# A change to a kernel

A Trainium2 kernel in Tile. Each change is traced through the code before it is run; then its result is given, and at the end why.

## The inputs

From the reference program:

~~~python
D_MODEL = 1024
BATCH = 1
SEQ = 256
DEPTH = 1
GRID_W = 64
N_MEM = 256
EPS = 1e-6
ATT_HEADS = 8
ATT_KV_HEADS = 2
ATT_HEAD_DIM = 64
ATT_WIDTH = ATT_HEADS * ATT_HEAD_DIM
KV_WIDTH = ATT_KV_HEADS * ATT_HEAD_DIM
ROPE_THETA = 10000.0
Q_BLOCK = 128
SGU_GROUPS = 4
SGU_WIDTH = 512
SGU_GROUP_CH = SGU_WIDTH // SGU_GROUPS
SGU_CHUNK = 128
IN_COLS = ATT_WIDTH + 2 * KV_WIDTH + 2 * SGU_WIDTH + 2 * D_MODEL
X_HEADS = 4
X_HEAD_DIM = 128
X_WIDTH = X_HEADS * X_HEAD_DIM
N_GROUPS = 4
EXPERTS_PER_GROUP = 4
N_EXPERTS = N_GROUPS * EXPERTS_PER_GROUP
TOP_K = 2
D_EXPERT = 512
DEPTH_2 = 2
N_MIXERS = 4
HEADS_PER_GROUP = 4
GROUP_WIDTH = D_MODEL // N_MIXERS
HD = GROUP_WIDTH // HEADS_PER_GROUP
MIX_WIDTH = N_MIXERS * GROUP_WIDTH
NSA_HEADS = HEADS_PER_GROUP
NSA_CMP_LEN = 32
NSA_CMP_STRIDE = 16
NSA_CMP_HIDDEN = 4 * HD
NSA_SEL_LEN = 64
NSA_TOPK = 16
NSA_WINDOW = 512
DIFF_HEADS = HEADS_PER_GROUP
DIFF_QK_DIM = HD // 2
DIFF_V_DIM = HD
GLA_HEADS = HEADS_PER_GROUP
HG_DK = HD
def setup_inputs(seed=0):
    out = dict(first_inputs(seed))
    for name, value in second_inputs(seed + 1).items():
        if name != "x":
            out[name + "_2"] = value
    return out
def setup_inputs(seed=0):
    import zlib
    import numpy as np
    out = dict(_drawn_inputs(seed))
    spreads = {}
    factors = {'nsa_qk_gain_2': 3.591,
     'diff_qk_gain_2': 3.562,
     'gla_norm_2': 2.947,
     'hgrn_norm_2': 3.634,
     'ple_norm_2': 19.249,
     'diff_lambda_2': 2.776,
     'diff_norm_2': 4.055}
    for name, (base, spread) in spreads.items():
        noise = np.random.default_rng([zlib.crc32(name.encode()), seed]).standard_normal(out[name].shape)
        drawn = base * np.exp(spread * noise) if base else spread * noise
        out[name] = __import__('jax').numpy.asarray(drawn.astype(out[name].dtype))
    for name, factor in factors.items():
        out[name] = (out[name] * factor).astype(out[name].dtype)
    return out
~~~

## The kernel

This version passes the check below. Parts that the changes do not touch are left out, as marked.

~~~python
import math
from contextlib import ExitStack, contextmanager
from functools import partial
from types import SimpleNamespace
import numpy as np
import concourse.bass as bass
import concourse.tile as tile
from concourse import mybir
from concourse._compat import with_exitstack
F32 = mybir.dt.float32
F32R = mybir.dt.float32r
BF16 = mybir.dt.bfloat16
I32 = mybir.dt.int32
# ... lines 14 to 16 left out
AX = mybir.AxisListType
PSUM = bass.MemoryType.PSUM
S = 256
# ... lines 20 to 25 left out
def _rows(w, rows):
    k, n = w.shape
    return w.reshape(k // (128 * rows), rows, 128, n).transpose(0, 2, 1, 3)
def _gcol(g):
    return g.reshape(-1, 128).T
def _constants():
    f = np.float32
    r = np.arange(128)
    c = {}
    c["ident"] = np.eye(128, dtype=f)
    c["fold32"] = np.eye(32, dtype=f)[r % 32]
    ones = np.concatenate([r[:, None] < r[None, :], np.ones((128, 128), bool)], 1)
    c["before"] = np.where(ones, np.uint16(0x3F80), np.uint16(0)).view(f)
    c["uincl"] = (r[:, None] <= r[None, :]).astype(f)
# ... lines 40 to 46 stand in the diff
        m = same & ((r[:, None] // lv) % 2 == 0) & ((r[None, :] // lv) % 2 == 1)
        c[f"lev{lv}"] = m.astype(f)[:, (r // lv) % 2 == 1]
    rows = S // 64
    row_ids = np.repeat(np.arange(rows), 64).astype(f)
    col_ids = np.tile(np.arange(64), rows).astype(f)
    inv = (f(10000.0) ** (-np.arange(16, dtype=f) / f(16))).astype(f)
    ang = np.concatenate([row_ids[:, None] * inv, col_ids[:, None] * inv], -1).astype(f)
    cc, ss = np.cos(ang), np.sin(ang)
    c["cos"] = np.repeat(cc, 2, 1).reshape(2, 128, 64).transpose(1, 0, 2).reshape(128, 128)
    sg = np.stack([-ss, ss], -1).reshape(S, 64)
    c["sin"] = sg.reshape(2, 128, 64).transpose(1, 0, 2).reshape(128, 128)
    n = np.arange(15)
    ok = (n[None, :] * 16 + 31) <= np.arange(S)[:, None]
    okp = np.zeros((2, 128, 16), f)
    okp[:, :, :15] = ok.reshape(2, 128, 15)
    c["cmpok"] = okp.transpose(1, 0, 2).reshape(128, 32)
    bb = np.full((2, 128, 16), NEG, f)
    bb[:, :, :15] = np.where(ok, f(0), f(NEG)).reshape(2, 128, 15)
# ... lines 65 to 84 left out
_ORDER1 = (
    "mn ck0 ck1 cv0 cv1 xn q0 q1 q2 tb ro v0 v1 ln u0 u1 tq h0 h1 g0 h2 h3 g1 h4 h5 g2 h6 h7 g3 s0 s1 "
# ... lines 87 to 91 left out
MIX1 = dict(t8=3, t4=5, g8=2, e4=4, early=("rows", "qk", "sq", "w_sT", "v", "k_z", "g8", "e4", "tmp2"))
MIX2 = dict(t8=3, g3=3, g2=2, f4=2, qn=1, early=("at", "g3", "ld", "zg", "zh", "gqt", "gkt", "gb", "k2", "vsw", "nk_t", "nq_t", "hid", "cbl", "hv", "sm"))
_QPERM = np.concatenate([np.arange(h * 64, h * 64 + 64) for p in range(4) for h in (p, p + 4)])
def _layout(i):
    a = {}
    cat = np.concatenate
    a["x"] = i["x"].reshape(2, 128, D).transpose(1, 0, 2)
    a["mem"] = i["mem"].reshape(2, 128, D).transpose(1, 0, 2)
    a["consts"] = cat([np.asarray(v, np.float32) for v in _CONSTS.values()], 1)
# ... lines 101 to 108 left out
    q, k, v, su, sv, ga, gb = np.split(w, [512, 640, 768, 1280, 1792, 2816], axis=1)
# ... lines 110 to 118 left out
    gu = np.stack([i["w_gate"][0], i["w_up"][0]], 1).reshape(16, 2, 2, 4, 128, 512)
    a["w_gu1"] = gu.transpose(0, 1, 2, 4, 3, 5)
    a["w_d1"] = i["w_down"][0].reshape(16, 4, 128, 2, 512).transpose(0, 3, 2, 1, 4)
    for l in range(2):
        off = np.cumsum([0] + _IN2)
        w = i["w_in_2"][l]
        (nq, kc, vc, ks, vs, kw, vw, ng, dq, dk, dv, gq, gk, gv, glr, gog, rq, rf, ri, rog) = (
            w[:, a0:a1] for a0, a1 in zip(off[:-1], off[1:]))
# ... lines 127 to 133 left out
        a[f"gc_{l}"] = np.stack([np.tile(g[0], 2), np.tile(g[2], 2), np.tile(g[3], 2), np.tile(g[1], 2),
                                 np.tile(dg[0], 4), np.tile(dg[1], 4)], 1)
        a[f"norms_{l}"] = cat([np.tile(i["diff_norm_2"][l], 4), np.tile(i["gla_norm_2"][l], 4),
                               np.tile(i["hgrn_norm_2"][l], 4)]).reshape(1, -1)
# ... lines 138 to 147 left out
    gu = np.stack([i["moe_w_gate_2"][0], i["moe_w_up_2"][0]], 1).reshape(8, 2, 2, 4, 128, 7, 512)
    a["w_gu2"] = gu.transpose(0, 5, 1, 2, 4, 3, 6)
    a["w_d2"] = i["moe_w_down_2"][0].reshape(8, 7, 2, 2, 128, D).transpose(0, 1, 2, 4, 3, 5)
    a["lb"] = i["hgrn_lb_logits_2"].reshape(1, 512)
    return {k: np.ascontiguousarray(v) for k, v in a.items()}
# ... lines 153 to 161 left out
        self.early, self.first, self.rest = early, first, rest
    def tile(self, shape, dt, name, tag=None, **k):
        return (self.first if (tag or name) in self.early else self.rest).tile(shape, dt, name=name, tag=tag or name, **k)
class _Prog:
    def __init__(self, ctx, tc, io, dump):
        self.tc, self.nc, self.io, self.dump_to = tc, tc.nc, io, dump
# ... lines 168 to 174 left out
        self.ahead, self.once = [], []
        self.rs_ins = None
        self.sp = None
# ... lines 178 to 181 left out
        self.psC = _Banks(*ones)
        self.psD, self.psL = _Banks(pairs[0]), _Banks(pairs[1])
        self.psG = _Banks(ones[0], pairs[2], ones[1], pairs[2])
        self.psS, self.psO = _Banks(pairs[2], pairs[2], ones[0]), _Banks(ones[1])
        self.consts = self.cp.tile([128, _CW], F32, name="consts")
        self.ident = self.c("ident")
        self.x = self.cp.tile([128, 2, D], F32, name="xres")
        self.ss = self.cp.tile([128, 2, 4], F32, name="ss_x")
        self.ss_n, self.gates = 0, []
        self.side = []
# ... lines 192 to 198 left out
        self.mm_ins = None
# ... lines 200 to 203 left out
    def phase(self, name, hl, raw=0, early=(), whole=False, **counts):
        self.counts = counts
        with ExitStack() as ctx:
            pool = lambda n, bufs: ctx.enter_context(self.tc.tile_pool(name=name + n, bufs=bufs))
            first, dead = self.raws, early and pool("_e", 2)
# ... lines 209 to 218 left out
        self.sp = None
    def c(self, name):
        o, w = _COFF[name]
        return self.consts[:, o:o + w]
# ... lines 223 to 226 left out
        return self.sp.tile([128, 2048], dt, name=name, tag="t8", bufs=self.counts["t8"])
# ... lines 228 to 230 left out
        return self.sp.tile(shape, dt, name=name, tag=tag, bufs=self.counts[tag])
    def bank(self, pool, name):
        return pool.take(name)
    def load(self, ap, cols=2048):
        if self.ahead:
            return self.ahead.pop(0)
        if self.turn_of == len(self.raws) and self.once:
            w = self.once.pop(0)
            self.nc.sync.dma_start(w[:, :cols], ap)
            return w
        w = self.raws[self.turn_of % len(self.raws)].tile([128, 2048], F32, name="raw")
        self.turn_of += 1
        self.nc.sync.dma_start(w[:, :cols], ap)
        return w
# ... lines 245 to 260 left out
    def split(self, src):
# ... lines 262 to 268 left out
        lo = nc.vector.tensor_tensor(wl, src, wh.bitcast(F32), op=ALU.subtract)
# ... lines 270 to 273 left out
    def weights(self, ap, kt):
# ... lines 275 to 279 left out
        def at(k, c0=0, c1=cols):
# ... lines 281 to 283 left out
    def later(self, chunks, do):
        self.late.append([chunks, do])
    def run_late(self, whole=False):
        due, self.late = self.late, []
        for n, do in due:
            if whole or n <= 1:
                for ins in do():
                    self.behind((ins,), (self.last_split[0 if ins.ins.engine == mybir.EngineType.Activation else 1],))
            else:
                self.late.append([n - 1, do])
    def behind(self, ins, last):
        for i, to in zip(ins, last):
            if not to:
                continue
            self.tc.add_manual_dep(i.ins, to.ins.name, mybir.DependencyInfo(
                mybir.DependencyClass.NoSync, mybir.DependencyReason.DATA), reason="issue order")
# ... lines 300 to 303 left out
        self.mm_ins = nc.tensor.matmul(out, lhs[0], rhs[0], start=False, stop=last)
    def warm(self, n):
        ps = self.bank(self.psC, "ps_w")
        for _ in range(n):
            ins = self.nc.tensor.matmul(ps, self.still, self.still[:, None, :].to_broadcast([128, 4, 128]), start=True, stop=True)
# ... lines 309 to 315 left out
    def rsqrt(self, dst, src, mul, add, n, pool=False):
# ... lines 317 to 330 left out
    def zero(self, t, to=0.0):
        self.behind((self.nc.gpsimd.memset(t, to),), (self.rs_ins,))
    def squares(self, c, n, ts=(0, 1)):
        w = D // n
        for t in ts:
            ins = self.nc.scalar.activation(self.junk[:, :w], self.x[:, t, c * w:(c + 1) * w], AF.Square,
# ... lines 337 to 343 left out
    def scale_by(self, x, rs):
        nc = self.nc
        xs = self.t8("xs").rearrange("p (t d) -> p t d", t=2)
        for c in range(2):
            sl = slice(c * 512, (c + 1) * 512)
# ... lines 349 to 369 left out
    def split_evac(self, hi, lo, src, scale=None):
        nc = self.nc
        if scale is None:
            return nc.scalar.copy(hi, src), nc.vector.tensor_tensor(lo, src, hi.bitcast(F32), op=ALU.subtract)
        return (nc.scalar.activation(hi, src, AF.Identity, scale=scale),
                nc.vector.scalar_tensor_tensor(lo, src, scale, hi.bitcast(F32), op0=ALU.mult, op1=ALU.subtract))
    def transposed(self, xs, gain, pool=None, tag="t8"):
# ... lines 377 to 379 left out
        for k2 in range(4):
# ... lines 381 to 385 left out
            for k in range(2):
                kk = 2 * k2 + k
                ins = self.split_evac(hi[:, kk], lo[:, kk], ps[:, k], gain[:, kk:kk + 1])
        self.gates, self.tr_ins = [()] * 2 + [ins] * 8, ins
        return hi, lo
    def part_out(self, w, ps, xt, k0, n, g, first, last):
# ... lines 392 to 396 left out
        if last:
            xs = self.x[:, :, g * 256:(g + 1) * 256]
            nc.vector.tensor_tensor(xs, xs, ps, op=ALU.add)
            self.squares(g, 4)
    def turned(self, src, name, pool):
        ps = self.bank(pool, name).rearrange("p (c t) -> p c t", c=2)
        for c in range(2):
            for t in range(2):
                self.nc.tensor.transpose(ps[:, c, t * 128:(t + 1) * 128], src(c, t), self.ident)
        return ps
# ... lines 407 to 410 left out
        nc.vector.tensor_reduce(mx, sc, axis=AX.X, op=ALU.max, negate=True)
# ... lines 412 to 417 left out
        ps = self.turned(lambda c, t: pr[:, t, c * 128:(c + 1) * 128], "ps_p", self.psS)
# ... lines 419 to 422 left out
        nc, io = self.nc, self.io
# ... lines 424 to 631 left out
        steps = dict(mn=mem_norm, xn=norm, ln=unit_norm, tb=tables, ro=rotate, tq=turn_qk, cn=cross_norm)
# ... lines 633 to 644 left out
        nc, io = self.nc, self.io
# ... lines 646 to 649 left out
        nc, io = self.nc, self.io
# ... lines 651 to 659 left out
        lg = self.bank(self.psB, "ps_lg")[:, :2 * n].rearrange("p (t n) -> p t n", t=2)
# ... lines 661 to 669 left out
    def small(self, name, *shape):
        return self.sp.tile([128, *shape], F32, name=name, bufs=1)
    def fill(self, n=1):
        for _ in range(n):
            if self.side:
                self.side.pop(0)()
    def before(self, v):
        nc = self.nc
        m, n = v.shape[1:]
        gt, eq, r = self.small("bf_gt", m, n, n), self.small("bf_eq", m, n, n), self.small("bf_r", m, n)
        sh = [128, m, n, n]
        other, own = v[:, :, None, :].to_broadcast(sh), v[:, :, :, None].to_broadcast(sh)
        lower = self.c("lower").rearrange("p (e o) -> p e o", o=8)[:, None, :n, :n].to_broadcast(sh)
        nc.vector.tensor_tensor(eq, other, own, op=ALU.is_equal)
        nc.vector.tensor_tensor(gt, other, own, op=ALU.is_gt)
        nc.vector.tensor_tensor(eq, eq, lower, op=ALU.mult)
        nc.vector.tensor_tensor(gt, gt, eq, op=ALU.add)
        nc.vector.tensor_reduce(r, gt, axis=AX.X, op=ALU.add)
        return r
# ... lines 689 to 691 left out
        nc.vector.tensor_reduce(m, v, axis=AX.X, op=ALU.max)
# ... lines 693 to 697 left out
        self.nc.vector.tensor_reduce(r, e, axis=AX.X, op=ALU.add)
        self.nc.vector.reciprocal(r, r)
        return r
    def top2(self, v, n, mask):
        nc = self.nc
        e = self.exps("top", v, n)
        nc.vector.tensor_tensor(e, e, mask, op=ALU.mult)
        nc.vector.tensor_tensor(e, e, self.shares("top_s", e, n)[:, :, None].to_broadcast([128, 2, n]), op=ALU.mult)
        return e
    def ranks(self, mask, n):
        nc = self.nc
        ps = self.bank(self.psC, "ps_rk")[:, :2 * n].rearrange("p (t n) -> p t n", t=2)
        before = self.c("before").bitcast(BF16)
# ... lines 711 to 713 left out
        rk = self.small("ranks", 2, n)
# ... lines 715 to 726 left out
        def low(t, c, last=None):
            sl = slice(c * 512, (c + 1) * 512)
            ins = nc.vector.scalar_tensor_tensor(l[:, t, sl], self.x[:, t, sl], rs[:, t:t + 1], h[:, t, sl].bitcast(F32),
                                                 op0=ALU.mult, op1=ALU.subtract)
            self.behind((ins,), (last,))
            return ins
        return (h, l), low, hi
    def gate_splits(self, rows, low, ev):
        self.last_ev = ev[7]
        self.gates = [(rows, low), (rows, ev[0][1]), (rows, ev[2][1]), (ev[1][0], ev[4][1]), (ev[4][0], ev[6][1]), ev[7]]
    def tokens_of(self, mask, n):
        ps = self.bank(self.psC, "ps_ct")[:, :n]
        for t in range(2):
            self.nc.tensor.matmul(ps, self.c("before").bitcast(BF16)[:, 128:], mask[:, t], start=t == 0, stop=t == 1)
        return ps
# ... lines 742 to 744 left out
        nc.vector.tensor_reduce(m, cnt, axis=AX.X, op=ALU.max)
        f = self.sp.tile([128, 1], I32, name="flag", bufs=1)
# ... lines 747 to 751 left out
        nc.vector.scalar_tensor_tensor(over, past[0], past[1], comb, op0=ALU.is_gt, op1=ALU.mult)
        some = nc.values_load(flag[0:1, 0:1])
        raws, self.raws, ahead, self.ahead = self.raws, [r for r in self.raws if r not in (self.base, self.hls[0])], self.ahead, []
# ... lines 755 to 800 left out
        self.raws, self.ahead = raws, ahead
# ... lines 802 to 806 left out
        nc, io = self.nc, self.io
        gain = self.gcols[:, 3]
        rs = self.rstd_x()
        self.once = [self.t8("x_t")]
        ps = self.logits(gain, self.w_r[0], 20, self.once[0])
        lg = self.small("lg", 2, 20)
        for t in range(2):
            nc.vector.scalar_tensor_tensor(lg[:, t], ps[:, t], rs[:, t:t + 1], self.b_r, op0=ALU.mult, op1=ALU.add)
        parts, low, rows = self.split_rows(rs)
        low(0, 0), low(0, 1)
        r = self.before(lg.rearrange("p t (s n) -> p (t s) n", n=4)).rearrange("p (t s) n -> p t s n", t=2)
        sh = [128, 2, 4, 4]
        sel = self.small("sel", 2, 4)
        selb = sel[:, :, :, None].to_broadcast(sh)
        mask = self.sp.tile([128, 2, 16], BF16, name="mask", bufs=1)
        groups = lambda a: a.rearrange("p t (g e) -> p t g e", g=4)
# ... lines 823 to 826 left out
        rk = self.ranks(mask, 16)
# ... lines 828 to 834 left out
        comb = self.small("comb", 2, 16)
# ... lines 836 to 838 left out
        st = {}
        def places(g):
            oh = self.sp.tile([128, 2, 4, 64], F32R, name="oh")
            for t in range(2):
                nc.vector.tensor_tensor(oh[:, t], self.c("slots")[:, None, :64].to_broadcast([128, 4, 64]),
                                        rk[:, t, 4 * g:4 * g + 4, None].to_broadcast([128, 4, 64]), op=ALU.is_equal)
            st["oh", g] = oh
            st["xe", g] = self.t8("xe").rearrange("p (k e s) -> p k e s", k=8, e=4)
        def gather(g, k):
            oh, xe = st["oh", g], st["xe", g]
            ps = self.bank(self.psC if g else self.psG, "ps_ga")[:, :256].rearrange("p (e s) -> p e s", e=4)
            for n, (t, h) in enumerate((t, h) for t in range(2) for h in range(2)):
                nc.tensor.matmul(ps, parts[h][:, t, k * 128:(k + 1) * 128], oh[:, t], start=n == 0, stop=n == 3)
            if k % 2:
                nc.vector.tensor_scalar(xe[:, k], ps, gain[:, k:k + 1], None, op0=ALU.mult)
            else:
                nc.scalar.activation(xe[:, k], ps, AF.Identity, scale=gain[:, k:k + 1])
# ... lines 856 to 862 left out
            oht = self.sp.tile([128, 256], F32R, name="oht", bufs=3)
            cw = self.sp.tile([128, 1], F32, name="cw", bufs=3)
# ... lines 865 to 869 left out
        def products(ps, xs, aps, first=True, last=True):
            ws = [self.load_halves(ap) for ap in aps]
            for k in range(4):
                for b in range(2):
                    nc.tensor.matmul(ps[64 * b:64 * b + 64], xs(k, b), ws[b][k // 2][:, k % 2 * 512:(k % 2 + 1) * 512],
                                     start=first and k == 0, stop=last and k == 3)
# ... lines 876 to 891 left out
            ht = self.sp.tile([128, 4, 128], F32, name="ht")
# ... lines 893 to 906 left out
                        self.mm_ins = nc.tensor.matmul(y[2 * t + c], st["oht", j][0][:, t * 128:(t + 1) * 128], o,
                                                       start=j + n == 0, stop=j == 7 and n == 1)
# ... lines 909 to 912 left out
        flag = self.overflow_flag(self.tokens_of(mask, 16), 64)
# ... lines 914 to 963 left out
        xs = self.scale_by(x, rq)
# ... lines 965 to 981 left out
    def mixer2(self, l):
        nc, io = self.nc, self.io
        one = lambda name, *shape: self.sp.tile([128, *shape], F32, name=name, bufs=1)
        rows = one("rows2", _R2W)
# ... lines 986 to 994 left out
        pos = one("pos", 2, 16)
# ... lines 996 to 1012 left out
        turned = partial(self.turned, pool=self.psS)
# ... lines 1014 to 1075 left out
        def narrow():
            w = self.weights(io[f"w_sm_{l}"], 8)
            ps = self.bank(self.psD, "ps_sm").rearrange("p (m t) -> p m t", m=2)
            self.proj_t(ps[:, 0], w, 0, xt, 8)
            for k in range(8):
                self.mm3(ps[:28, 1], w(k, 128, 156), [a[:, k, :] for a in xt], k == 0, k == 7)
            v.k2 = one("k2", 2, 256)
            for j in range(2):
                nc.vector.tensor_copy(v.k2[:64, j], ps[64 * j:64 * j + 64, 0])
                nc.scalar.copy(v.k2[64:, j, :255], ps[64 * j:64 * j + 64, 0, 1:])
            v.sm = self.sp.tile([28, 256], F32, name="sm", bufs=1)
            nc.vector.tensor_copy(v.sm, ps[:28, 1])
# ... lines 1088 to 1192 left out
        def to_mix(c2):
# ... lines 1194 to 1201 left out
            sl = slice(2 * c2, 2 * c2 + 2)
            self.split_evac(v.mix[0][:, sl], v.mix[1][:, sl], ps)
        def out(g, m):
# ... lines 1205 to 1208 left out
            w, bank, parts, n = v.out[g]
# ... lines 1210 to 1213 left out
        steps = dict(si=sparse_in, sn=sparse_norm, dn=diff_norm, dv=diff_v, nr=narrow, gi=gate_in, ga=gates, qk=linear_qk,
# ... lines 1215 to 1228 left out
    def linear_attention(self, qt, kt, b):
        nc = self.nc
        at = self.sp.tile([128, 8, 3, 128], F32, name="at", tag="at", bufs=1)
        zs, xk = [], []
        for _ in range(2):
# ... lines 1234 to 1241 left out
        def fill_z(z, e, lv, first=False):
            sl = slice(0, lv) if first else slice(lv, 2 * lv)
            part = lambda a: a.rearrange("p c (n s) -> p c n s", s=2 * lv)[:, :, :, sl]
            place = lambda a: a.rearrange("p c i (m s) -> p c (i m) s", s=min(lv, 64))
            if lv == 128:
                part = lambda a: a[:, :, 128:].rearrange("p c (m s) -> p c m s", s=64)
# ... lines 1248 to 1268 left out
        turn = [0]
        def level(lv, vv=None, out=None):
# ... lines 1271 to 1313 left out
            sh = [128, 8, 64 // lv, lv]
            if lv < 32:
                mask = self.c(f"lev{lv}").rearrange("p (n s) -> p n s", s=lv)[:, None].to_broadcast(sh).bitcast(U32)
# ... lines 1317 to 1326 left out
    def compressed(self, l, k2, pos, cw2, gc, q_t, ng, out):
        nc, io = self.nc, self.io
        ps = self.bank(self.psD, "ps_ch").rearrange("p (j c) -> p j c", j=2)
# ... lines 1330 to 1346 left out
        ps = self.bank(self.psD, "ps_cht")[:, :128].rearrange("p (j c n) -> p j c n", j=2, c=2)
# ... lines 1348 to 1354 left out
        for c in range(2):
            sh = [128, 4, 15]
            nc.vector.scalar_tensor_tensor(hv[:, c, :, :15], th[:, 1, c, None].to_broadcast(sh), 1.0,
                                           ps[:, 1, c, None, :15].to_broadcast(sh), op0=ALU.add, op1=ALU.mult)
        ps = self.bank(self.psD, "ps_cc")
# ... lines 1360 to 1376 left out
        ps = self.bank(self.psD, "ps_kct")
# ... lines 1378 to 1384 left out
        ps = self.bank(self.psD, "ps_cs")[:, :128].rearrange("p (t h n) -> p t h n", t=2, h=4)
# ... lines 1386 to 1391 left out
        nc.vector.tensor_reduce(mx, s3, axis=AX.X, op=ALU.max)
        nc.vector.tensor_tensor(s3, s3, mx[:, :, None].to_broadcast([128, 8, 15]), op=ALU.subtract)
        nc.scalar.activation(s3, s3, AF.Exp)
        nc.vector.tensor_reduce(mx, s3, axis=AX.X, op=ALU.add)
# ... lines 1396 to 1403 left out
        ps = self.bank(self.psD, "ps_pc")
# ... lines 1405 to 1408 left out
        ps = self.bank(self.psD, "ps_co").rearrange("p (c t) -> p c t", c=2)
# ... lines 1410 to 1451 left out
    def diff_head(self, l, q_t, k_t, lam):
# ... lines 1453 to 1463 left out
        def head(h):
# ... lines 1465 to 1467 left out
            for c in range(2):
                g = 2 * h + c
                u, r = g // 4, slice(32 * (g % 4), 32 * (g % 4) + 32)
# ... lines 1471 to 1477 left out
                for t in range(2):
                    sl = slice(t * 128, t * 128 + 128 * (t + 1))
                    m = mx[:, 2 * c + t:2 * c + t + 1]
                    nc.vector.tensor_reduce(m, sc[:, sl], axis=AX.X, op=ALU.max, negate=True)
                    nc.scalar.activation(pr[:, sl], sc[:, sl], AF.Exp, bias=m, accum_out=sm[:, 2 * c + t:2 * c + t + 1])
                prs.append(pr)
# ... lines 1484 to 1486 left out
            for c in range(2):
# ... lines 1488 to 1491 left out
                for n in range(3):
                    nc.tensor.transpose(ps[:, n], p[:, n * 128:(n + 1) * 128], self.ident)
                nc.scalar.copy(pts[:, c], ps[:, :3])
            return pts
        return head
    def ple_rows(self, l):
        nc, io = self.nc, self.io
        p = self.load(io[f"p_t_{l}"].rearrange("p k t -> p (k t)"), 512)
# ... lines 1500 to 1502 left out
        for t in range(2):
            for c in range(2):
# ... lines 1505 to 1508 left out
                nc.scalar.copy(pp[:, t, c * 512:(c + 1) * 512], ps)
        return pp
    def ple(self, l, pp=None):
# ... lines 1512 to 1514 left out
        xs = self.rms_x()
        pp = pp or self.ple_rows(l)
        xt = self.transposed(xs, self.gcols[:, 6 + 3 * l])
        for g in range(4):
# ... lines 1519 to 1522 left out
            sl = slice(g * 256, (g + 1) * 256)
            th = self.sp.tile([128, 2, 256], F32, name="ple_th")
            nc.scalar.activation(th, ps, AF.Tanh, scale=0.5)
            nc.vector.scalar_tensor_tensor(th, th, 1.0, pp[:, :, sl], op0=ALU.add, op1=ALU.mult)
            nc.vector.scalar_tensor_tensor(self.x[:, :, sl], th, 0.5, self.x[:, :, sl], op0=ALU.mult, op1=ALU.add)
            if l == 0:
                self.squares(g, 4)
            else:
                nc.sync.dma_start(self.out[:, :, sl], self.x[:, :, sl])
        self.dump(f"h{l}c", self.x)
    def ffn(self):
        nc, io = self.nc, self.io
        xs = self.rms_x()
        pp = self.ple_rows(0)
        xt = self.transposed(xs, self.gcols[:, 5])
        y = [self.bank(self.psA, "ps_fy") for _ in range(4)]
        for j in range(14):
# ... lines 1540 to 1542 left out
            hl = self.sp.tile([128, 2, 256], F32R, name="ffl")
            for m in range(2):
# ... lines 1545 to 1548 left out
                nc.scalar.activation(sg, ps[:, 0], AF.Silu)
                nc.vector.tensor_tensor(sg, sg, ps[:, 1], op=ALU.mult)
                nc.scalar.copy(hh[:, m], sg)
                nc.vector.tensor_tensor(hl[:, m], sg, hh[:, m].bitcast(F32), op=ALU.subtract)
            wd = self.weights(io["w_fd"][j], 2)
            for k in range(2):
                for t in range(2):
                    for c in range(2):
                        self.mm3(y[2 * t + c], [a[:, k, t * 128:(t + 1) * 128] for a in (hh, hl)],
                                 wd(k, c * 512, (c + 1) * 512), j + k == 0, j == 13 and k == 1)
        for t in range(2):
            for c in range(2):
                xs = self.x[:, t, c * 512:(c + 1) * 512]
                nc.vector.tensor_tensor(xs, xs, y[2 * t + c], op=ALU.add)
                self.squares(c, 2, (t,))
        self.dump("h0b", self.x)
        return pp
    def moe2(self):
        nc, io = self.nc, self.io
        gain = self.gcols[:, 8]
        rs = self.rstd_x()
        self.once = [self.t8("once"), self.t8("x_t")]
        ps = self.logits(gain, self.w_r[1], 8, self.once[1])
        lg = self.small("lg", 2, 8)
        nc.vector.tensor_tensor(lg, ps, rs[:, :, None].to_broadcast([128, 2, 8]), op=ALU.mult)
        parts, low, rows = self.split_rows(rs)
# ... lines 1575 to 1712 stand in the diff
                ins = nc.tensor.transpose(ps[:, k * 128:(k + 1) * 128], h[:, k * 128:(k + 1) * 128], self.ident)
                self.behind((ins,), (self.mm_ins,))
            return ps
        def up(n):
            p, f = divmod(n, 7)
            xe = st["xe", p]
            h = self.sp.tile([128, 512], F32, name="he", bufs=1)
            for a in range(2):
                for c in range(2):
                    w = self.weights(of("w_gu2", p, f, a, c), 4)
                    if c == 0:
                        ps = self.bank(self.psD, "ps_gu")
                    for k in range(4):
                        self.mm3(ps, [x[:, 4 * c + k] for x in xe], w(k), c + k == 0, c == 1 and k == 3)
                    if 2 * a + c == 1:
                        turn_h(n - 1)
                    elif 2 * a + c == 3 and turns:
                        turns.pop(0)()
                    else:
                        self.fill()
                if a == 0:
                    self.later(ahead - 1, lambda ps=ps: (nc.scalar.activation(h, ps, AF.Silu),))
                else:
                    self.later(ahead - 1, lambda ps=ps: (nc.vector.tensor_tensor(h, h, ps, op=ALU.mult),))
            st["h", n] = h
        def turn_h(n):
# ... lines 1739 to 1745 stand in the diff
            p, f = divmod(n, 7)
            if f == 0:
                st["yd", p] = [self.bank(self.psB, "ps_yd") for _ in range(2)]
            yd, ht = st["yd", p], st["ht", n]
            for c in range(2):
                w = self.weights(of("w_d2", p, f, c), 2)
                for k in range(2):
                    for i in range(2):
                        self.mm3(yd[i], [x[:, 2 * c + k] for x in ht], w(k, i * 512, (i + 1) * 512),
                                 f + c + k == 0, f == 6 and c + k == 2)
                if c == 0:
# ... lines 1757 to 1802 stand in the diff
                    places(g)
                    self.side += [partial(gather, g, k) for k in range(8)]
                up(n)
            else:
                self.run_late(True)
                turn_h(n - 1)
# ... lines 1809 to 1826 stand in the diff
@with_exitstack
def tile_two_blocks(ctx, tc, io, out, dump=None, start=None):
    p = _Prog(ctx, tc, io, dump)
    p.out = out
    def block1():
        with p.phase("mix1", 1, **MIX1):
            p.mixer1()
        with p.phase("moe1", 0, raw=6, whole=True, t8=3):
            p.moe1()
    def layer0():
        with p.phase("mix2_0", 0, **MIX2):
            p.first_norm = not start
# ... lines 1839 to 1856 left out
def kernel(**inputs):
# ... lines 1858 to 1862 left out
    for name, a in _layout({k: np.asarray(v) for k, v in inputs.items()}).items():
# ... lines 1864 to 1870 left out
~~~

## The check

Each version is built for the chip and then run in the instruction-level simulator with its race detector on. The run must end, and the outputs must be finite and agree with the reference within bounds. A version can fail by a data race, a semaphore race, a deadlock, NaN or inf, wrong values, a read of memory that it has not written, or a refusal by the build. The simulator fills memory that was never written with NaN and refuses most reads of bytes that still belong to an earlier tile. Tile gives a tile its slot at its first write; tiles of one tag take their slots in the order in which the code first writes them, while other ready work may be reordered; a deadlock over slots is found when the kernel is built. The race detector takes semaphore waits and drains, with what follows from them, as order. Queue order serves between TensorE's matmuls and transposes, except in the row-tile case below; on another engine it does not order a compute instruction's write after an earlier compute instruction's read, whatever the distance. It also counts as data races, when nothing orders them, two engines on one PSUM bank and 32-partition quadrant, reads included; two matmuls from different row tiles of one tiling mode into one bank and quadrant; and two Pool instructions in which different Q7 cores both read or both write the same 16 partitions, the cores being counted from each operand's start partition. A wait on an engine's compute instruction covers its earlier compute instructions. Most reads of SBUF or PSUM bytes last written under another tensor's name are refused, padding included.

## Change 1, to the kernel above

~~~diff
--- before.py
+++ after.py
@@ -40,7 +40,6 @@
     c["causal"] = np.where(r[None, :] <= r[:, None], f(0), f(NEG))
     c["slots"] = np.broadcast_to(np.arange(128, dtype=f) - 1000, (128, 128))
     c["place"] = np.broadcast_to(np.arange(8, dtype=f), (128, 8))
-    c["ahead"] = np.broadcast_to(np.where(np.arange(8) == 0, f(1000), f(0)), (128, 8))
     c["lower"] = np.broadcast_to(np.tri(8, k=-1, dtype=f).reshape(1, 64), (128, 64))
     for lv in (1, 2, 4, 8, 16):
         same = (r[:, None] // (2 * lv)) == (r[None, :] // (2 * lv))
@@ -1575,138 +1574,126 @@
         low(0, 0), low(0, 1)
         mask = self.sp.tile([128, 2, 8], BF16, name="mask", bufs=1)
         ins = nc.vector.tensor_scalar(mask, self.before(lg), 1.5, None, op0=ALU.is_lt)
-        low(1, 0, ins)
+        st = {}
+        cnt = self.small("cnt8", 8)
+        nc.vector.tensor_copy(cnt, self.tokens_of(mask, 8))
+        place, pos = self.c("place"), self.before(cnt[:, None, :])[:, 0]
+        hot, tmp = self.small("hot", 8, 8), self.small("hot_t", 2, 8, 8)
+        sh = [128, 8, 8]
+        nc.vector.tensor_tensor(hot, pos[:, None, :].to_broadcast(sh), place[:, :, None].to_broadcast(sh), op=ALU.is_equal)
+        nc.vector.tensor_tensor(tmp[:, 0], hot, place[:, None, :].to_broadcast(sh), op=ALU.mult)
+        wide = self.small("wide", 8)
+        nc.vector.tensor_reduce(wide, tmp[:, 0], axis=AX.X, op=ALU.add)
+        idx = self.sp.tile([128, 8], I32, name="idx", bufs=1)
+        last = nc.vector.tensor_copy(idx, wide)
+        def in_order(name, a):
+            o = self.small(name, 2, 8)
+            for t in range(2):
+                ins = nc.vector.tensor_tensor(tmp[:, t], hot, a[:, t, None, :].to_broadcast(sh), op=ALU.mult)
+                self.behind((ins,), (last,))
+            nc.vector.tensor_reduce(o, tmp, axis=AX.X, op=ALU.add)
+            return o
         rk = self.ranks(mask, 8)
-        comb = self.top2(lg, 8, mask)
-        st = {}
-        def order():
-            cnt = self.tokens_of(mask, 8)
-            place, c8 = self.c("place"), self.small("cnt8", 8)
-            nc.vector.tensor_tensor(c8, cnt, self.c("ahead"), op=ALU.add)
-            pos = self.before(c8[:, None, :])[:, 0]
-            hot, tmp = self.small("hot", 8, 8), self.small("hot_t", 2, 8, 8)
-            sh = [128, 8, 8]
-            nc.vector.tensor_tensor(hot, pos[:, None, :].to_broadcast(sh), place[:, :, None].to_broadcast(sh), op=ALU.is_equal)
-            nc.vector.tensor_tensor(tmp[:, 0], hot, place[:, None, :].to_broadcast(sh), op=ALU.mult)
-            idx = self.sp.tile([128, 8], I32, name="idx", bufs=1)
-            wide = self.small("wide", 8)
-            nc.vector.tensor_reduce(wide, tmp[:, 0], axis=AX.X, op=ALU.add)
-            nc.vector.tensor_copy(idx, wide)
-            for n, a in (("rk_o", rk), ("comb_o", comb)):
-                o = self.small(n, 2, 8)
-                for t in range(2):
-                    nc.vector.tensor_tensor(tmp[:, t], hot, a[:, t, None, :].to_broadcast(sh), op=ALU.mult)
-                nc.vector.tensor_reduce(o, tmp, axis=AX.X, op=ALU.add)
-                st[n] = o
-            nc.vector.tensor_scalar(wide, pos, 5.5, 64.0, op0=ALU.is_lt, op1=ALU.mult)
+        low(1, 0, last)
+        rk_o = in_order("rk_o", rk)
+        def weigh():
+            st["comb"] = comb = self.top2(lg, 8, mask)
+            st["comb_o"] = in_order("comb_o", comb)
+            nc.vector.tensor_scalar(wide, pos, 4.5, 64.0, op0=ALU.is_lt, op1=ALU.mult)
             past = self.small("past", 2, 8)
             nc.vector.tensor_tensor(past, rk, wide[:, None, :].to_broadcast([128, 2, 8]), op=ALU.subtract)
             nc.vector.tensor_tensor(wide, cnt, wide, op=ALU.subtract)
             st["past"] = past
             st["flag"] = self.overflow_flag(wide, 64)
-            st["idx"] = idx
-        def load_order():
-            _, e = nc.values_load_multi_w_load_instructions(st["idx"][0:1, :], engines=(mybir.EngineType.SP,), min_val=0, max_val=7)
-            st["e"] = e
+        _, expert = nc.values_load_multi_w_load_instructions(idx[0:1, :], engines=(mybir.EngineType.SP,), min_val=0, max_val=7)
         def of(name, p, *i):
-            if p == 0:
-                return io[name][(0, *i)]
-            return io[name][(bass.ds(st["e"][p], 1), *i)].rearrange("o p k c -> (o p) k c")
-        groups = dict(f=(0, 1, 128), p=(6, 2, 64), a=(1, 2, 128), b=(3, 2, 128), c=(5, 1, 128))
+            return io[name][(bass.ds(expert[p], 1), *i)].rearrange("o p k c -> (o p) k c")
+        groups = dict(a=(0, 2, 128), n=(5, 3, 64), b=(2, 2, 128), c=(4, 1, 128))
         def places(g):
             p, n, w = groups[g]
-            oh = self.sp.tile([128, 2, n, w], F32R, name="oh", tag="ohp" if g == "p" else "oh", bufs=1)
-            r = rk if g == "f" else st["rk_o"]
+            oh = self.sp.tile([128, 2, n, w], F32R, name="oh", tag="oh", bufs=1)
             ins = nc.vector.tensor_tensor(oh, self.c("slots")[:, None, None, :w].to_broadcast([128, 2, n, w]),
-                                          r[:, :, p:p + n, None].to_broadcast([128, 2, n, w]), op=ALU.is_equal)
-            if g != "f":
-                self.behind((ins,), self.last_ev[1:])
+                                          rk_o[:, :, p:p + n, None].to_broadcast([128, 2, n, w]), op=ALU.is_equal)
             st["oh", g] = oh
-            if g == "p":
-                st["xe", 6] = self.sp.tile([128, 8, 128], F32, name="xp", bufs=1)
+            if g == "n":
+                st["xn"] = self.sp.tile([128, 8, 3, 64], F32, name="xn", bufs=1)
                 return ins
             for i in range(n):
-                st["oh", p + i] = oh[:, :, i]
                 xe = self.t8("xe", F32R)
                 st["xe", p + i] = [xe[:, h * 1024:(h + 1) * 1024].rearrange("p (k s) -> p k s", k=8) for h in range(2)]
             return ins
         def gather(g, k):
             p, n, w = groups[g]
             oh = st["oh", g].rearrange("p t e s -> p t (e s)")
-            ps = self.bank(self.psG if g == "f" else self.psC, "ps_ga")[:, :n * w]
+            first = g in "an"
+            ps = self.bank(self.psG if first else self.psC, "ps_ga")[:, :n * w]
             for i, (t, h) in enumerate((t, h) for t in range(2) for h in range(2)):
                 ins = nc.tensor.matmul(ps, parts[h][:, t, k * 128:(k + 1) * 128], oh[:, t], start=i == 0, stop=i == 3)
-                if g != "f":
+                if not first:
                     self.behind((ins,), (self.mm_ins,))
             def empty():
-                if g == "p":
-                    return nc.scalar.activation(st["xe", 6][:, k], ps, AF.Identity, scale=gain[:, k:k + 1]),
+                if g == "n":
+                    return nc.scalar.activation(st["xn"][:, k].rearrange("p e s -> p (e s)"), ps, AF.Identity, scale=gain[:, k:k + 1]),
                 ins = ()
                 for i in range(n):
                     xe = st["xe", p + i]
                     ins += self.split_evac(xe[0][:, k], xe[1][:, k], ps[:, i * 128:(i + 1) * 128], gain[:, k:k + 1])
                 return ins
-            if g == "f":
+            if first:
                 return empty()
             self.later(1, empty)
         def turn(p):
+            n = 1 if p < 5 else 2
+            oh = self.sp.tile([128, 2, n, 128 // n], F32, name="oh1", bufs=1)
+            w = 128 // n
+            nc.vector.tensor_tensor(oh, self.c("slots")[:, None, None, :w].to_broadcast([128, 2, n, w]),
+                                    rk_o[:, :, p, None, None].to_broadcast([128, 2, n, w]), op=ALU.is_equal)
             ps = self.bank(self.psC, "ps_oh")
             for t in range(2):
-                nc.tensor.transpose(ps[:, t * 128:(t + 1) * 128], st["oh", p][:, t].bitcast(F32), self.ident)
-            oht = self.sp.tile([128, 256], F32R, name="oht", bufs=1)
-            nc.scalar.copy(oht, ps[:, :256])
-            st["oht", p] = oht
-        def turn_narrow():
-            oh = st["oh", "p"].rearrange("p t e s -> p t (e s)").bitcast(F32)
-            ps = self.bank(self.psC, "ps_oh")
-            for t in range(2):
-                nc.tensor.transpose(ps[:, t * 128:(t + 1) * 128], oh[:, t], self.ident)
-            for t in range(2):
-                nc.tensor.matmul(ps[:, 256:258], oh[:, t], st["comb_o"][:, t, 6:8], start=t == 0, stop=t == 1)
-            oht = self.sp.tile([128, 256], F32R, name="ohtn", bufs=1)
-            cw = self.small("cw", 1)
-            nc.scalar.copy(oht, ps[:, :256])
+                nc.tensor.transpose(ps[:, t * 128:(t + 1) * 128], oh[:, t].rearrange("p n s -> p (n s)"), self.ident)
+            if n == 1:
+                st["oht", p] = oht = self.sp.tile([128, 256], F32R, name="oht", bufs=1)
+                nc.scalar.copy(oht, ps[:, :256])
+                return
             for b in range(2):
                 r = slice(64 * b, 64 * b + 64)
-                nc.scalar.copy(cw[r], ps[r, 256 + b:257 + b])
-            st["oht", 6] = oht, cw
-        def products(out, xs, kt, aps, first, last):
-            ws = [self.load(ap.rearrange("p k c -> p (k c)")) for ap in aps]
-            n = 4 // kt
-            for k in range(kt):
-                for i in range(n):
-                    for b in range(2):
-                        sl = slice(64 * b, 64 * b + 64)
-                        ins = nc.tensor.matmul(out[i][sl], xs(k, sl), ws[b][:, (n * k + i) * 512:(n * k + i + 1) * 512],
-                                               start=first and k == 0, stop=last and k == kt - 1)
-                        self.behind((ins,), (self.mm_ins,))
-                        self.mm_ins = ins
-        def narrow(f, part):
+                nc.scalar.copy(ohn[r, b], ps[r, :256])
+        def products(out, xs, ws, first, last):
+            for k, (x, w) in enumerate(zip(xs, ws)):
+                for b in range(2):
+                    ins = nc.tensor.matmul(out[64 * b:64 * b + 64], x, w[b], start=first and k == 0, stop=last and k + 1 == len(xs))
+                    self.behind((ins,), (self.mm_ins,))
+                    self.mm_ins = ins
+        def narrow(m):
             both = range(2)
-            if part < 2:
+            if m > 0:
+                j, f = divmod(m - 1, 7)
+                if f == 0:
+                    st["yn"] = self.bank(self.psL, "ps_yn")
+                for c in both:
+                    w = self.load(of("w_d2", 5 + j, f, c).rearrange("p k c -> p (k c)"))
+                    products(st["yn"], [st["htn"][:, 2 * c + k] for k in both],
+                             [[w[:, (2 * k + b) * 512:(2 * k + b + 1) * 512] for b in both] for k in both],
+                             f + c == 0, f == 6 and c == 1)
+                if f == 6:
+                    finish(5 + j, [st["yn"]])
+            if m < 21:
+                j, f = divmod(m, 7)
+                if f == 2:
+                    self.side.append(partial(turn, 5 + j))
                 ps = self.bank(self.psD, "ps_gn")
                 for c in both:
-                    products([ps], lambda k, sl: st["xe", 6][:, 4 * c + k, sl], 4,
-                             [of("w_gu2", 6 + b, f, part, c) for b in both], c == 0, c == 1)
-                if part == 0:
-                    st["hn"] = self.sp.tile([128, 512], F32, name="hn", bufs=1)
-                    self.later(ahead, lambda: (nc.scalar.activation(st["hn"], ps, AF.Silu),))
-                    return
-                hn = st["hn"]
-                self.later(ahead, lambda: (nc.vector.tensor_tensor(hn, hn, ps, op=ALU.mult),))
-                turns.append(turn_hn)
-                return
-            if f == 0:
-                st["yd", 6] = [self.bank(self.psL, "ps_yn") for _ in both]
-            for c in both:
-                products(st["yd", 6], lambda k, sl: st["htn"][:, 2 * c + k, sl], 2,
-                         [of("w_d2", 6 + b, f, c) for b in both], f + c == 0, f == 6 and c == 1)
-            if f == 6:
-                finish(6, st["yd", 6], st["oht", 6][1])
-        def turn_hn():
-            ps = turned(st["hn"])
-            htn = st["htn"] = self.sp.tile([128, 4, 128], F32, name="htn", tag="hn", bufs=1)
-            self.later(ahead - 1, lambda: (nc.scalar.copy(htn.rearrange("p k s -> p (k s)"), ps),))
+                    w = [self.load(of("w_gu2", 5 + j, f, a, c).rearrange("p k c -> p (k c)")) for a in both]
+                    products(ps, [st["xn"][:, 4 * c + k, j] for k in range(4)],
+                             [[w[b][:, k * 512:(k + 1) * 512] for b in both] for k in range(4)], c == 0, c == 1)
+                hn = self.sp.tile([128, 512], F32, name="hn", bufs=1)
+                self.later(ahead, lambda: (nc.scalar.copy(hn, ps),))
+                turns.append(partial(turn_hn, hn))
+        def turn_hn(hn):
+            ps = turned(hn).rearrange("p (k b s) -> p k b s", k=4, b=2)
+            htn = st["htn"] = self.sp.tile([128, 4, 64], F32, name="htn", bufs=1)
+            self.later(ahead - 1, lambda: (nc.scalar.activation(htn, ps[:, :, 0], AF.Silu),
+                                           nc.vector.tensor_tensor(htn, htn, ps[:, :, 1], op=ALU.mult)))
         def turned(h):
             ps = self.bank(self.psC, "ps_ht")
             for k in range(4):
@@ -1739,7 +1726,7 @@
             if n < 0:
                 return
             ps = turned(st["h", n])
-            ht = [self.sp.tile([128, 4, 128], F32R, name="ht" + i) for i in "hl"]
+            ht = [self.sp.tile([128, 4, 128], F32R, name="ht" + i, bufs=1) for i in "hl"]
             self.later(ahead - 1, lambda: self.split_evac(*(t.rearrange("p k s -> p (k s)") for t in ht), ps))
             st["ht", n] = ht
         def down(n):
@@ -1757,46 +1744,43 @@
                     self.fill()
             if f == 6:
                 finish(p, yd)
-        def finish(p, yd, scale=None):
+        def finish(p, yd):
             st["o", p] = []
-            for c in range(2):
+            for c, y in enumerate(yd):
                 o = [self.sp.tile([128, 512], F32R, name="oe" + i, tag="oe", bufs=3) for i in "hl"]
-                self.later(1 + c, lambda o=o, y=yd[c]: self.split_evac(o[0], o[1], y, scale))
+                self.later(1 + c, lambda o=o, y=y: self.split_evac(o[0], o[1], y))
                 st["o", p].append(o)
             self.side += [partial(scatter, p, c, t) for c in range(2) for t in range(2)]
         def scatter(p, c, t):
             ps = self.bank(self.psC, "ps_sc")
-            oht = st["oht", p][0] if p == 6 else st["oht", p]
+            oht, o = (st["oht", p], st["o", p][c]) if p < 5 else (ohn[:, c], st["o", p][0])
             for i in range(2):
-                ins = nc.tensor.matmul(ps, oht[:, t * 128:(t + 1) * 128], st["o", p][c][i], start=i == 0, stop=i == 1)
+                ins = nc.tensor.matmul(ps, oht[:, t * 128:(t + 1) * 128], o[i], start=i == 0, stop=i == 1)
                 self.behind((ins,), (self.mm_ins,))
                 self.mm_ins = ins
             xo = self.x[:, t, c * 512:(c + 1) * 512]
-            def empty():
-                if p == 6:
-                    return nc.vector.tensor_tensor(xo, xo, ps, op=ALU.add),
-                w = comb[:, t, 0:1] if p == 0 else st["comb_o"][:, t, p:p + 1]
-                return nc.vector.scalar_tensor_tensor(xo, ps, w, xo, op0=ALU.mult, op1=ALU.add),
-            if p == 5:
+            empty = lambda: (nc.vector.scalar_tensor_tensor(xo, ps, st["comb_o"][:, t, p:p + 1], xo, op0=ALU.mult, op1=ALU.add),)
+            if p == 4:
                 st["last"] = *empty(), self.squares(c, 2, (t,))
             else:
                 self.later(1, empty)
         turns, ahead = [], len(self.hl) // 2
-        thirds = {round(2 + 1.85 * i): divmod(i, 3) for i in range(21)}
-        self.gate_splits(rows, low(1, 1, places("f")), [gather("f", k) for k in range(8)])
-        order()
-        at = {(0, 3): "a", (2, 3): "b", (4, 3): "c"}
-        for n in range(43):
-            if n == 1:
-                load_order()
-                places("p")
-                self.side += [partial(gather, "p", k) for k in range(8)]
-            if n < 42:
+        steps = {int(1 + 1.55 * m): m for m in range(22)}
+        low(1, 1, places("a"))
+        ev = [gather("a", k) for k in range(8)]
+        places("n")
+        evn = [gather("n", k) for k in range(8)]
+        self.gates = [(evn[7][0], ev[7][3])]
+        ohn = self.sp.tile([128, 2, 256], F32R, name="ohn", bufs=1)
+        nc.gpsimd.memset(ohn.bitcast(F32), 0.0)
+        at = {(1, 2): "b", (3, 2): "c"}
+        for n in range(36):
+            if n < 35:
                 p, f = divmod(n, 7)
-                if f == 2:
+                if n == 1:
+                    weigh()
+                if f == 4:
                     self.side.append(partial(turn, p))
-                if n == 5:
-                    self.side.append(turn_narrow)
                 if (p, f) in at:
                     self.fill(99)
                     g = at[p, f]
@@ -1809,18 +1793,15 @@
                 self.run_late(True)
             if n > 0:
                 down(n - 1)
-            if n in thirds:
-                if thirds[n] == (0, 0):
-                    self.fill(99)
-                    self.run_late(True)
-                narrow(*thirds[n])
+            if n in steps:
+                narrow(steps[n])
         self.run_late(True)
         self.fill(99)
         add, sq = st["last"]
         self.gates = [(), (sq, add), (sq, add)]
         flat = lambda a: a.rearrange("p k c -> p (k c)")
         self.load_ahead(flat(io["p_t_1"]), flat(io["w_pp_1"]), flat(io["w_ple_1"][0]), flat(io["w_ple_1"][1]))
-        self.overflow(st["flag"], parts, gain, comb, (st["past"], 64 - 1000.5), 8, 7,
+        self.overflow(st["flag"], parts, gain, st["comb"], (st["past"], 64 - 1000.5), 8, 7,
                       lambda e, f, a, c: io["w_gu2"][bass.ds(e, 1), f, a, c].rearrange("o p k c -> (o p) (k c)"),
                       lambda e, f, c: io["w_d2"][bass.ds(e, 1), f, c].rearrange("o p k c -> (o p) (k c)"))
         self.dump("h1b", self.x)
~~~

### Trace

1. Hunks in order.
- Constants: row `ahead` (8 columns) is dropped.
- moe2 head: `order` and `load_order` become straight code (`cnt8`, `hot`, `hot_t`, `wide`, `idx`, `rk_o`). `weigh` runs later. Expert registers are read on SP before any weight load.
- Groups: `a` = places 0-1, `n` = places 5-7 at 64 slots, `b` = 2-3, `c` = 4. is followed by new tiles: `xn`, `oh1`, `ohn`.
- `products`/`narrow`: one call does the down of the previous step, then gate and up of the present step, using psL and psD.
- `ht` gets bufs=1.
- `finish`/`scatter`: narrow experts have one `o` pair and use `ohn[:, c]`; the last place is 4.
- Loop: 36 trips, `steps = {int(1 + 1.55 * m): m for m in range(22)}`, `at = {(1, 2): "b", (3, 2): "c"}`.
- `overflow` takes `st["comb"]`.

2. Constants. The only printed reader of `self.c("ahead")` is the removed line. The other `ahead` names are the list `self.ahead` and the local count. This closes.

3. Ordering arithmetic. `hot[place, e]` is 1 where `pos[e]` equals the place; `tmp[:, 0]`, which is `hot` times the index, summed over e, gives the expert at each place. `pos` counts larger tokens-per-expert values, so place 0 is the fullest. Places 0..4 hold 128, and `pos < 4.5` selects exactly those five. `past` and `cnt` stay in expert order, and `overflow` indexes `past` so. The second `before` reuses `bf_r` with bufs=1, and its first holder ended with `mask`. Values agree.

4. Does `weigh` write before its readers? It runs at n == 1; the first scatter follows `finish(0)` at n = 7. `tmp`, `wide` and `hot` are single tiles with tracked accesses. This closes.

5. Narrow arithmetic. Gate goes to partitions 0-63 and up to 64-127 of `ps_gn`; `hn` copies both. The transpose gives columns (k b s) = 4 x 2 x 64, and `htn` is Silu of b=0 times b=1. ScalarE and VectorE both read that bank, but the multiply also reads `htn` written by the activation, so it waits for it. The down product puts output columns 0-511 on partitions 0-63 and 512-1023 on 64-127. `ohn[0:64, 0]` and `ohn[64:128, 1]` hold the one-hot and the rest is memset to zero, so `scatter(p, c, t)` picks half c. The Trainium skill's PSUM page clears written bits per bank and quadrant, so the two 64-row accumulations in one bank do not clear each other. This part is right.

6. t8 slots. Two `xe` tiles are now written before the raw loads use `once` and `x_t`. Could that exhaust t8? The count for this phase is in left-out lines, so nothing is concluded. Likewise `ohn.bitcast(F32)` is memset as F32 and read as F32R; no printed rule decides that.

7. Space. `xn` is 8*3*64*4 = 6144 bytes against `xp` 4096; `ohn` 2048 and `oh1` 1024 replace `ohp` 1024 and `ohtn` 1024; `htn` adds 1024 beside `hn`. `ht` loses a buffer of each pair if the default is 2 (4096). The growth is about zero; the whole total cannot be formed.

8. Narrow schedule by hand. m = 0 at n = 1; m = 1 at int(2.55) = 2; m = 7 at int(11.85) = 11; m = 14 at int(1 + 21.7) = 22; m = 21 at int(33.55) = 33. In `narrow(m)` the down step is `divmod(m - 1, 7)`, so f == 6 occurs at m = 7, 14, 21. `finish(5)` is traced at n = 11, `finish(6)` at n = 22, `finish(7)` at n = 33.

9. Who writes `o` before `scatter` reads it? `finish` only queues the write: `self.later(1 + c, lambda o=o, y=y: self.split_evac(o[0], o[1], y))`. For a narrow expert c = 0, so it waits for the next `run_late`. `finish` also appends four scatters to `self.side`. `scatter` traces `nc.tensor.matmul(ps, ..., o[i], ...)` immediately when popped. A `run_late` must therefore come between `finish` and the pop.

10. n = 11: the next trip is n = 12, not in `at`, so `up(12)` first calls `weights`. The body of `weights` is left out, but the countdown in chunks implies the queued work is run there; `fill` comes after it. This one closes. n = 33: n = 34 likewise starts with `up(34)`, whose three fills follow a weight chunk. The four scatters are then popped over `up(34)` and `down(33)`, and a `run_late(True)` precedes the final `fill(99)`. This closes too.

11. n = 22: after `down(21)`, `narrow(14)` calls `finish(6)`, then continues with `self.load` and `products` for j = 2, f = 0. `load` is printed whole and calls no `run_late`; `products` calls none; the rest of `narrow` only queues work. The trip ends. n = 23: `divmod(23, 7)` = (3, 2), which is in `at` as "c". The first effect there is `self.fill(99)`, ahead of `places(g)` and `up(n)`. It empties `side`, including all four `scatter(6, c, t)`. Does anything before it run the queued evacuation? The lines from the loop head to `fill(99)` are n == 1 `weigh`, the f == 4 append, then the fill. Nothing runs it.

12. Consequence: eight matmuls read both tiles of `st["o", 6][0]` while no write of those tiles has been traced. The dependency then runs the wrong way: the split that should feed them comes after them. Tile assigns the slot at first write, so these reads hit a tile without data. In the earlier version the fills at n = 3, 17, 31 were not directly behind a `finish`, and the first narrow step (n = 2) had `self.fill(99)` then `self.run_late(True)`; the new coincidence of 22 and 23 comes from the 1.55 spacing with `(3, 2)`.

13. Weighing. The read before write in trip 23 is fixed by the trace, independent of timing. The t8 question in step 6 is only possible and rests on unseen counts. The forecast is a read of an `oe` tile never written, met while tracing or on the first simulation.

Verdict before the run: it reads memory that it has not written, or goes out of bounds (chance of passing: 6 in 100).

### Result

The version read memory that it had not written, or went out of bounds.

~~~text
RuntimeError: Attempt to read data for sbuf tensor oeh_15351 (id: 2193) accessed memory that's potentially conflicting with
  - oel_15125 (line 163, id: 2147)
~~~

## Trying a fix

Steps 11 and 12 found it: trip 23 empties `side` before the pair queued by `finish(6)` is written. The message's `oeh_15351` fits that first unwritten half, and `oel_15125` an earlier tile of tag `oe` on those bytes. A repair must let the evacuation be traced before its scatters.

~~~diff
--- before.py
+++ after.py
@@ -1774,5 +1774,5 @@
         ohn = self.sp.tile([128, 2, 256], F32R, name="ohn", bufs=1)
         nc.gpsimd.memset(ohn.bitcast(F32), 0.0)
-        at = {(1, 2): "b", (3, 2): "c"}
+        at = {(1, 2): "b", (3, 3): "c"}
         for n in range(36):
             if n < 35:
~~~

Trip 23 now starts with `up(23)`, whose first weight chunk likely runs the evacuation before a fill. Five queued scatters shrink to two by trip 24, so `fill(99)` likely fits the banks of `psC`. Group c's eight gathers should end in trip 26, before place 4 starts at 28. Left-out code of `weights`, and faults after trip 23, remain the risk. Chance of passing: 77 in 100.

The patched version passed the check.

The run confirms that moving group c to (3, 3) closes the refused read; the patched version was not run on a chip. It cures the fault by tracing the evacuation before its scatters. Group c's gathers start one trip later. That `weights` runs late work, and that `psC` has room for two scatters, were guesses at left-out lines. `scatter` still has no guard, so another spacing could bring the fault back.

## Why change 1 failed

The deciding rule is the check's: a tile must be written before it is read, and a write queued through `later` counts only once `run_late` traces it. Before the change the fills at n = 3, 17 and 31 did not directly follow a `finish`, and the loop called `self.run_late(True)` before the first narrow step. A chip would be harmed by the code's order too: the matmuls would read whatever an earlier tile left in those bytes, and the split would follow the read.

The trace in hindsight. Steps 9, 11 and 12 decided it. The arithmetic holds on recount: int(1 + 1.55 * 14) = 22, divmod(23, 7) = (3, 2), eight matmuls, old fills at 3, 17 and 31. The patched version keeps the t8 allocations and `ohn.bitcast(F32)`, so step 6's doubts and step 7's unformed space total are settled for the check. Step 10 relied on the left-out body of `weights` running late work; the pass agrees with that but does not show it.

To carry over. When a schedule's spacing is changed, list each trip that queues an evacuation through `later` and check that `run_late` traces it before any `fill` that pops its readers, whether by one or by `fill(99)`.
